# A change to a kernel

A Trainium2 kernel in Tile. Each change is traced through the code before it is run; then its result is given, and at the end why.

## The inputs

From the reference program:

~~~python
D_MODEL = 1024
BATCH = 1
SEQ = 256
DEPTH = 2
GRID_W = 64
CTX_LEN = 256
EPS = 1e-6
ROPE_THETA = 10000.0
Q_BLOCK = 128
LRU_WIDTH = 512
LRU_BLOCKS = 8
LRU_BLOCK = LRU_WIDTH // LRU_BLOCKS
CONV_W = 4
LRU_C = 8.0
MLA_HEADS = 8
MLA_Q_RANK = 256
MLA_KV_RANK = 128
MLA_NOPE = 64
MLA_ROPE = 32
MLA_V = 64
MLA_SCALE = (MLA_NOPE + MLA_ROPE) ** -0.5
GQA_HEADS = 8
GQA_KV_HEADS = 2
GQA_GROUP = GQA_HEADS // GQA_KV_HEADS
GQA_DIM = 64
GQA_SCALE = GQA_DIM ** -0.5
N_BRANCH = 3
BRANCH_W = 512
N_GROUPS = 4
EXPERTS_PER_GROUP = 8
N_EXPERTS = N_GROUPS * EXPERTS_PER_GROUP
TOP_K = 2
D_EXPERT = 256
KV_SIZES = (LRU_WIDTH, MLA_KV_RANK, MLA_ROPE, GQA_KV_HEADS * GQA_DIM, GQA_KV_HEADS * GQA_DIM)
Q_SIZES = (LRU_WIDTH, MLA_Q_RANK, GQA_HEADS * GQA_DIM, N_BRANCH * D_MODEL)
KV_SIDE = LRU_WIDTH + MLA_KV_RANK + MLA_ROPE + 2 * GQA_KV_HEADS * GQA_DIM
D_IN = KV_SIDE + LRU_WIDTH + MLA_Q_RANK + GQA_HEADS * GQA_DIM + N_BRANCH * D_MODEL
~~~

The reference program's inputs, by name, type and shape:

~~~text
x: float32 [1, 256, 1024]
c: float32 [1, 1024]
ctx: float32 [1, 256, 1024]
c_ctx: float32 [1024]
w_mod: float32 [2, 1024, 6144]
b_mod: float32 [2, 6144]
g_mix: float32 [2, 1024]
g_ffn: float32 [2, 1024]
w_in: float32 [2, 1024, 5280]
conv_w: float32 [2, 4, 512]
conv_b: float32 [2, 512]
lru_wa: float32 [2, 2, 8, 64, 64]
lru_ba: float32 [2, 2, 512]
lru_wi: float32 [2, 2, 8, 64, 64]
lru_bi: float32 [2, 2, 512]
lru_lambda: float32 [2, 2, 512]
mla_gq: float32 [2, 256]
mla_wuq: float32 [2, 256, 768]
mla_gkv: float32 [2, 128]
mla_wukv: float32 [2, 128, 1024]
gqa_gq: float32 [2, 64]
gqa_gk: float32 [2, 64]
w_branch: float32 [2, 3, 512, 1024]
w_out: float32 [2, 1024, 1024]
moe_wg: float32 [2, 1024, 4]
moe_bg: float32 [2, 4]
moe_we: float32 [2, 1024, 32]
moe_be: float32 [2, 32]
moe_w1: float32 [2, 32, 1024, 256]
moe_w3: float32 [2, 32, 1024, 256]
moe_w2: float32 [2, 32, 256, 1024]
g_final: float32 [1024]
~~~

## The kernel

This version passes the check below. Parts that the changes do not touch are left out, as marked.

~~~python
import math
import numpy as np
import concourse.bass as bass
import concourse.tile as tile
from concourse import mybir
F32 = mybir.dt.float32
F32R = mybir.dt.float32r
BF16 = mybir.dt.bfloat16
I32 = mybir.dt.int32
AF = mybir.ActivationFunctionType
ALU = mybir.AluOpType
AX = mybir.AxisListType.X
PSUM = bass.MemoryType.PSUM
D, SEQ, CTX, DEPTH = 1024, 256, 256, 2
EPS = 1e-6
CAP = 64
NE = 32
W_BLOCKS = [(0, 256), (256, 256), (512, 160), (672, 256), (928, 256), (1184, 256),
            (1440, 256), (1696, 256), (1952, 256)] + [(2208 + 256 * i, 256) for i in range(12)]
W_OFF = {}
_o = 0
for _c, _n in W_BLOCKS:
    W_OFF[_c] = (_o, _n)
    _o += 8 * _n
CI, CPM, CPG, CON, COH, CTR, CRT, CIO, CSL = 0, 128, 256, 384, 416, 448, 576, 1600, 1856
NC = 1872 + 32
SGM, SGF, SCW, SCB, SBA, SBI, SLM, SGQ, SGKV, SHQ, SHK, SBM, SBR, SWR = (
    0, 8, 16, 32, 36, 44, 52, 60, 62, 63, 64, 65, 113, 114)
NS = 114 + 8 * 36
class Net:
    def __init__(self, tc, ap, dbg=None):
        self.tc, self.nc, self.ap, self.dbg = tc, tc.nc, ap, dbg or {}
        self.fallback, self.nw, self.nc2 = True, 4, 49
    def ps(self, tag, shape=(128, 512), dt=F32, name=None):
        return self.pp.tile(list(shape), dt, tag=tag, name=name or "ps_" + tag)
    def c2(self, shape=(128, 512), dt=F32, name="c2"):
        return self.mx.tile(list(shape), dt, tag="c2", name=name)
    def c8(self, shape=(128, 4, 512), dt=F32, name="c8"):
        return self.mx.tile(list(shape), dt, tag="c8", name=name)
    def tiny(self, shape, dt=F32, name="ty"):
        return self.ty.tile(list(shape), dt, name=name)
    def dump(self, name, ap):
        if name in self.dbg:
            self.nc.sync.dma_start(self.dbg[name], ap)
    def mark(self, name, ins):
        if hasattr(self, "marks"):
            self.marks.append((name, ins.ins.name))
    def dumpi(self, name, i, ap):
        if name in self.dbg:
            self.nc.sync.dma_start(self.dbg[name][:, i, :], ap)
    def wblock(self, src, shape):
        t = self.wp.tile([128, 2048], F32, tag="w", name="wblk")
        n = int(np.prod(shape))
        v = t[:, :n]
        if len(shape) == 2:
            v = v.rearrange("p (a b) -> p a b", b=shape[1])
        self.nc.sync.dma_start(v, src)
        return v
    def win(self, l, c):
        off, n = W_OFF[c]
        return self.wblock(self.ap["w_in"][l, :, off:off + 8 * n].rearrange("p (k c) -> p k c", c=n), (8, n))
    def rsqrt(self, out, ms, shape):
        v = self.nc.vector
        y, t = out, self.tiny(shape, name="nt")
        v.tensor_scalar(y.bitcast(I32), ms.bitcast(I32), -0.5, 1597463007.0, op0=ALU.mult, op1=ALU.add)
        for _ in range(3):
            v.tensor_tensor(t, y, y, op=ALU.mult)
            v.scalar_tensor_tensor(t, t, -0.5, ms, op0=ALU.mult, op1=ALU.mult)
            v.scalar_tensor_tensor(y, t, 1.5, y, op0=ALU.add, op1=ALU.mult)
    def bcast_rows(self, ps, cols):
        for t, c in enumerate(cols):
            self.nc.tensor.transpose(ps[:, 128 * t:128 * t + 128], c, self.ident)
    def stat(self, p, j, off, T):
        sq = self.sqp.tile([128, 512], F32, tag="sq", name="sq")
        self.nc.scalar.activation(sq[:, :T], self.xT[:, j, off:off + T], AF.Square)
        q = j % 4
        self.nc.tensor.matmul(p[32 * q:32 * q + 32, :T], self.ones32, sq[:, :T], start=j < 4, stop=j >= 4)
    def rstd(self, p, T):
        nc, TT = self.nc, T // 128
        rows = self.sqp.tile([128, 512], F32, tag="rows", name="rows")
        nc.vector.tensor_copy(rows[:, :T], p[:, :T])
        pc = self.ps("t", (128, 4, 128))
        for t in range(TT):
            nc.tensor.transpose(pc[:, t, :], rows[:, 128 * t:128 * t + 128], self.ident)
        ss = self.tiny([128, TT], name="ss")
        nc.vector.reduce_sum(ss, pc[:, :TT, :].rearrange("p t (c r) -> p t c r", r=32)[:, :, :, 0], axis=AX)
        ms = self.tiny([128, TT], name="ms")
        nc.vector.tensor_scalar(ms, ss, 1.0 / D, EPS, op0=ALU.mult, op1=ALU.add)
        r = self.tiny([128, TT], name="rs")
        self.rsqrt(r, ms, [128, TT])
        return r
    def rstd_b(self, r, T):
        pb = self.ps("m")
        self.bcast_rows(pb, [r[:, t:t + 1].to_broadcast([128, 128]) for t in range(T // 128)])
        return pb
    def x_rstd(self, off, T):
        p = self.ps("m")
        for j in range(8):
            self.stat(p, j, off, T)
        return self.rstd_b(self.rstd(p, T), T)
    def norm_h(self, pb, off, T, G, SH, j, out):
        nc = self.nc
        xh = self.sqp.tile([128, 512], F32, tag="sq", name="xh")
        nc.vector.tensor_tensor(xh[:, :T], self.xT[:, j, off:off + T], pb[:, :T], op=ALU.mult)
        for s in range(T // 256):
            r = 1 - s if T == 512 else 0
            c = slice(256 * s, 256 * s + 256)
            nc.scalar.activation(out[:, c], xh[:, c], AF.Identity, bias=SH[:, j, r:r + 1], scale=G[:, j, r:r + 1])
    def split(self, src, hi, lo, eng=None):
        self.nc.scalar.activation(hi, src, AF.Copy)
        (eng or self.nc.vector).tensor_tensor(lo, src, hi.bitcast(F32), op=ALU.subtract)
    def wsplit(self, w, c0, nk, m=128, eng=None):
        t = self.mx.tile([128, 2, 8, 128], F32R, tag="sp", name="spl")
        hi, lo = t[:, 0, :nk, :m], t[:, 1, :nk, :m]
        self.split(w[:, :nk, c0:c0 + m], hi, lo, eng)
        return hi, lo
    def dense(self, p, w, x, cs, first=True, last=True, mark=None):
        hi, lo = w
        nk = len(x)
        for k in range(nk):
            xh, xl = x[k]
            i = self.nc.tensor.matmul(p, hi[:, k, :], xh[:, cs], start=first and k == 0, stop=False)
            if k == 0 and mark:
                self.mark(mark, i)
            self.nc.tensor.matmul(p, hi[:, k, :], xl[:, cs], start=False, stop=False)
            self.nc.tensor.matmul(p, lo[:, k, :], xh[:, cs], start=False, stop=last and k == nk - 1)
    def c2r(self, name="c2r"):
        return self.mx.tile([128, 512], F32R, tag="c2", name=name)
    def mod_steps(self, l, b):
        st = {}
        def step(k):
            if k == 0:
                st["p"] = self.ps("m")
            p = st["p"]
            w = self.wblock(self.ap["w_mod"][l, 128 * k:128 * k + 128, 2048 * b:2048 * b + 2048], (2048,))
            for c in range(4):
                self.nc.tensor.matmul(p[32 * c:32 * c + 32, :], self.csil[:, k, :], w[:, 512 * c:512 * c + 512],
                                      start=k == 0, stop=k == 7)
            if k == 7:
                self.mod_end(l, b, p)
        return [lambda k=k: step(k) for k in range(8)]
    def mod_end(self, l, b, p):
        nc = self.nc
        m = self.sqp.tile([128, 512], F32, tag="rows", name="mrow")
# ... lines 145 to 176 left out
    def gain(self, sc, g):
        for r in range(2):
            self.nc.vector.scalar_tensor_tensor(sc[:, :, r], sc[:, :, r], 1.0, g, op0=ALU.add, op1=ALU.mult)
    def proj(self, tag, w, c0, m, cs, hT, mark=None):
        p = self.ps(tag)
        self.dense(p[:m, cs], self.wsplit(w, c0, 8, m), hT, cs, mark=mark)
        return p
    def mixer(self, l, stat):
# ... lines 185 to 188 left out
        lo, Tq = (0, 512) if full else (256, 256)
        L, A = slice(lo, 512), slice(0, 512)
# ... lines 191 to 194 left out
        for j in range(8):
            f = self.c2(name="hf")
            self.norm_h(pb, 0, 512, M[:, 8:16, :], M[:, 0:8, :], j, f)
            hi, lw = self.c2r("hTh"), self.c2r("hTl")
            self.split(f, hi, lw, g if j % 2 else v)
            hT.append((hi, lw))
        bd = self.wblock(ap["lru_bd"][l].rearrange("p (a b) -> p a b", b=128), (16, 128))
        xc = []
        for i in range(4):
# ... lines 204 to 207 left out
            x = self.c2(name="xc")
# ... lines 209 to 216 left out
        wuq = self.mx.tile([128, 2, 768], F32, tag="wuq", name="wuq")
        nc.sync.dma_start(wuq, ap["mla_wuq"][l].rearrange("(k p) c -> p k c", p=128))
        wukv = self.mx.tile([128, 1024], F32, tag="wukv", name="wukv")
        nc.sync.dma_start(wukv, ap["mla_wukv"][l])
        sp = self.lru_sp[l]
        yr = []
        def lru(i2):
            T_, A_, G_ = {}, {}, {}
            for i in (2 * i2, 2 * i2 + 1):
                for d in range(2):
                    col = 4 * d + i
                    pr = self.ps("acc")
                    nc.tensor.matmul(pr, bd[:, (0 * 2 + d) * 4 + i, :], xc[i], start=True, stop=True)
                    pi = self.ps("acc")
                    nc.tensor.matmul(pi, bd[:, (1 * 2 + d) * 4 + i, :], xc[i], start=True, stop=True)
                    t, a, gg = self.c2(name="lt"), self.c2(name="la"), self.c2(name="lg")
                    c1 = slice(col, col + 1)
                    s.activation(t, pr, AF.Tanh, bias=self.hba[l][:, c1], scale=0.5)
                    s.activation(a, t, AF.Exp, bias=self.lru_sn[l][:, c1], scale=self.lru_sn[l][:, c1])
                    s.activation(t, t, AF.Tanh, bias=sp[:, c1], scale=sp[:, c1])
                    s.activation(gg, pi, AF.Tanh, bias=self.hbi[l][:, c1], scale=0.5)
                    v.scalar_tensor_tensor(gg, gg, 1.0, xc[i], op0=ALU.add, op1=ALU.mult)
                    T_[i, d], A_[i, d], G_[i, d] = t, a, gg
            for k, t in T_.items():
                s.activation(t, t, AF.Sqrt, scale=0.25)
            for i in (2 * i2, 2 * i2 + 1):
                for d in range(2):
                    t, a, gg = T_[i, d], A_[i, d], G_[i, d]
                    v.scalar_tensor_tensor(t, a, 1.0, t, op0=ALU.add, op1=ALU.mult)
                    g.tensor_tensor(gg, gg, t, op=ALU.mult)
                    h = t
                    if d == 0:
                        v.tensor_tensor_scan(h, a, gg, 0.0, op0=ALU.mult, op1=ALU.add)
                    else:
                        v.tensor_tensor_scan(h[:, 255::-1], a[:, 255::-1], gg[:, 255::-1], 0.0,
                                             op0=ALU.mult, op1=ALU.add)
                        v.tensor_tensor_scan(h[:, :255:-1], a[:, :255:-1], gg[:, :255:-1], h[:, 0:1],
                                             op0=ALU.mult, op1=ALU.add)
                y = self.c2(name="yr")
                g.tensor_tensor(y[:, L], T_[i, 0][:, L], T_[i, 1][:, L], op=ALU.add)
                yr.append(y)
        def sq_of(x, cs):
            q = self.sqp.tile([128, 512], F32, tag="sq", name="sqn")
            s.activation(q[:, cs], x[:, cs], AF.Square)
            return q
        def tok_major(rows, parts):
            pc = self.ps("t", (128, 4, 128))
            for t in range(4):
                n = parts(t)
                if n:
                    nc.tensor.transpose(pc[:, t, :n], rows[:n, 128 * t:128 * t + 128], self.ident[:n, :n])
            return pc
        def bc(cols, tt):
            pb = self.ps("m")
            for t in range(tt, 4):
                nc.tensor.transpose(pb[:, 128 * t:128 * t + 128], cols(t), self.ident)
            return pb
        def rope_in(x, n, perm, cs, sn):
            pr = self.ps("acc")
            nc.tensor.matmul(pr[:n, :256], perm[:n, :n], x[:n, 256:], start=True, stop=True)
            a = self.c2(name="ra")
            v.tensor_tensor(a[:n, :256], pr[:n, :256], sn[:n], op=ALU.mult)
            g.tensor_tensor(x[:n, 256:], x[:n, 256:], cs[:n], op=ALU.mult)
            g.tensor_tensor(x[:n, 256:], x[:n, 256:], a[:n, :256], op=ALU.add)
        w = self.win(l, 512)
        p = self.proj("acc", w, 0, 128, A, hT, "ckv")
        ckv = self.c2(name="ckv")
        v.tensor_copy(ckv, p)
        lru(0)
        p = self.proj("acc", w, 128, 32, A, hT)
        kr = self.c2(name="kr")
        v.tensor_copy(kr[:32], p[:32])
        w = self.win(l, 1440)
        cq = [self.c2(name="cq") for _ in range(2)]
# ... lines 291 to 300 left out
        rows = self.sqp.tile([128, 512], F32, tag="rows", name="rows")
# ... lines 302 to 319 left out
        for i in range(4):
# ... lines 321 to 323 left out
            a, x = self.c2(name="ga"), self.c2(name="gx")
            s.activation(x[:, L], p[:, L], AF.Copy)
            s.activation(a[:, L], p[:, L], AF.Square)
            g.tensor_scalar(a[:, L], a[:, L], 0.044715, 1.0, op0=ALU.mult, op1=ALU.add)
# ... lines 328 to 330 left out
            v.scalar_tensor_tensor(a[:, L], a[:, L], 0.5, yr[i][:, L], op0=ALU.mult, op1=ALU.mult)
            self.dumpi(f"yr{l}", i, a)
            hi, lw = self.c2r("y0h"), self.c2r("y0l")
            self.split(a[:, L], hi[:, L], lw[:, L])
            y0.append((hi, lw))
        V = [self.c2(name="V") for _ in range(4)]
        for t in range(4):
            p = self.ps("acc")
            nc.tensor.matmul(p, ckv[:, 128 * t:128 * t + 128], wukv[:, 512:], start=True, stop=True)
            s.activation(V[t], p, AF.Copy)
        qr = []
        for i in range(2):
            p = self.ps("acc")
            for k in range(2):
                nc.tensor.matmul(p[:, L], wuq[:, k, 512 + 128 * i:640 + 128 * i], cq[k][:, L],
                                 start=k == 0, stop=k == 1)
            q = self.c2(name="qr")
            v.tensor_copy(q[:, L], p[:, L])
            qr.append(q)
        for i in range(2):
            rope_in(qr[i], 128, self.permM, self.cosM, self.sinM)
        zT = [None] * 8
        zs = [None] * 8
        st = {}
        def merge(b, j, y):
            if j % 2 == 0:
                st["m"] = self.win(l, 2208 + 1024 * b + 128 * j)
            if j % 4 == 0:
                st["b"] = self.wblock(ap["w_branch"][l, b, :, 512 * (j // 4):512 * (j // 4) + 512]
                                      .rearrange("(k p) c -> p k c", p=128), (4, 512))
            pm = self.proj("acc", st["m"], 128 * (j % 2), 128, L, hT, f"mg{b}.{j}")
            gt = self.c2(name="gt")
            s.activation(gt[:, L], pm[:, L], AF.Tanh, scale=0.5)
            pp = self.ps("acc")
            self.dense(pp[:, L], self.wsplit(st["b"], 128 * (j % 4), 4), y, L)
            if b == 0:
                zT[j] = self.c2(name="zT")
                v.scalar_tensor_tensor(zT[j][:, L], gt[:, L], 1.0, pp[:, L], op0=ALU.add, op1=ALU.mult)
                return
            v.scalar_tensor_tensor(gt[:, L], gt[:, L], 1.0, pp[:, L], op0=ALU.add, op1=ALU.mult)
            g.tensor_tensor(zT[j][:, L], zT[j][:, L], gt[:, L], op=ALU.add)
            if b == 2:
                hi, lw = self.c2r("zh"), self.c2r("zl")
                self.split(zT[j][:, L], hi[:, L], lw[:, L])
                zs[j] = (hi, lw)
        def softmax(pS, n):
            nb = self.tiny([128, 1], name="nb")
            v.reduce_max(nb, pS[:, :n], axis=AX, negate=True)
            P = self.c2(name="P")
            sm_ = self.tiny([128, 1], name="sm")
            s.activation(P[:, :n], pS[:, :n], AF.Exp, bias=nb, accum_out=sm_)
            r = self.tiny([128, 1], name="r")
            v.reciprocal(r, sm_)
            v.tensor_scalar(P[:, :n], P[:, :n], r, None, op0=ALU.mult)
            return P
        def attend_head(kT, qT, vcols, po, half):
            for st in range(t0 // 2, 2):
                nk = 256 * (st + 1)
                Ps = []
                for qt in range(2):
                    pS = self.ps("s")
                    a = 256 * st + 128 * qt
                    nc.tensor.matmul(pS[:, :nk], qT[:, a:a + 128], kT[:, :nk], start=True, stop=True)
                    Ps.append(softmax(pS, nk))
                for c2 in range(nk // 256):
                    pt = self.ps("t", (128, 2, 256))
                    for cc in range(2):
                        for qt in range(2):
                            c = 2 * c2 + cc
                            nc.tensor.transpose(pt[:, cc, 128 * qt:128 * qt + 128], Ps[qt][:, 128 * c:128 * c + 128],
                                                self.ident)
                    PT = self.c2((128, 2, 256), name="PT")
                    s.activation(PT, pt, AF.Copy)
                    for cc in range(2):
                        c = 2 * c2 + cc
                        nc.tensor.matmul(po[64 * half:64 * half + 64, 256 * st:256 * st + 256], vcols(c), PT[:, cc, :],
                                         start=c == 0, stop=c == nk // 128 - 1)
        def y_split(po, nm, i):
            hi, lw = self.c2r("yh"), self.c2r("yl")
            self.split(po[:, L], hi[:, L], lw[:, L])
            return hi, lw
        mods = self.mod_steps(0, 1) + self.mod_steps(0, 2) if full else []
        steps = [(0, j) for j in range(8)]
        def fill(y, n, nm):
            for _ in range(n):
                b, j = steps.pop(0)
                merge(b, j, y)
                for _ in range(nm):
                    if mods:
                        mods.pop(0)()
        y1 = []
        for i in range(4):
            QT = [self.c2(name="QT") for _ in range(2)]
            KT = [self.c2(name="KT") for _ in range(2)]
            p = self.ps("acc")
            for k in range(2):
                nc.tensor.matmul(p[:, L], wuq[:, k, 128 * i:128 * i + 128], cq[k][:, L], start=k == 0, stop=k == 1)
            p2 = self.ps("acc")
            nc.tensor.matmul(p2, wukv[:, 128 * i:128 * i + 128], ckv, start=True, stop=True)
            for hh in range(2):
                s.activation(QT[hh][0:64, L], p[64 * hh:64 * hh + 64, L], AF.Copy)
                h4 = (2 * i + hh) % 4
                g.tensor_copy(QT[hh][64:96, L], qr[i // 2][32 * h4:32 * h4 + 32, L])
                v.tensor_copy(KT[hh][0:64, :], p2[64 * hh:64 * hh + 64, :])
                g.tensor_copy(KT[hh][64:96, :], kr[:32, :])
            po = self.ps("o")
            for hh in range(2):
                h = 2 * i + hh
                attend_head(KT[hh][:96], QT[hh][:96], lambda c: V[c][:, 64 * h:64 * h + 64], po, hh)
            y1.append(y_split(po, "ym", i))
            fill(y0, (2, 3, 2, 1)[i], 2)
        w = self.win(l, 672)
        p = self.proj("acc", w, 0, 128, A, hT, "gk")
        gk = self.c2(name="gk")
        v.tensor_copy(gk, p)
        p = self.proj("acc", w, 128, 128, A, hT)
        gvT = self.c2(name="gvT")
        v.tensor_copy(gvT, p)
        gq = [self.c2(name="gq") for _ in range(4)]
        for i in range(4):
# ... lines 451 to 459 left out
        rows = self.sqp.tile([128, 512], F32, tag="rows", name="rows")
# ... lines 461 to 467 left out
        rows = self.sqp.tile([128, 512], F32, tag="rows", name="rows")
# ... lines 469 to 475 left out
        def head_bc(c, tt):
            ex = self.c2((128, 4, 128), name="ex")
            g.tensor_copy(ex[:, tt:].rearrange("p t (a b) -> p t a b", b=64),
                          rs[:, tt:, c:c + 2, None].to_broadcast([128, 4 - tt, 2, 64]))
            return bc(lambda t: ex[:, t], tt)
        pb = head_bc(8, 0)
        v.scalar_tensor_tensor(gk, gk, sm[:, SHK:SHK + 1], pb, op0=ALU.mult, op1=ALU.mult)
        rope_in(gk, 128, self.permG, self.cosG, self.sinG)
        gkd = [self.c2(name="gkd") for _ in range(2)]
        for kv in range(2):
# ... lines 486 to 488 left out
        for t in range(4):
            nc.tensor.transpose(pv_[:, t, :], gvT[:, 128 * t:128 * t + 128], self.ident)
        gv = self.c2((128, 4, 128), name="gv")
        s.activation(gv, pv_, AF.Copy)
        for i in range(4):
            pb = head_bc(2 * i, t0)
# ... lines 495 to 501 left out
        y2 = []
        for i in range(4):
            po = self.ps("o")
            for hh in range(2):
                kv = i // 2
                attend_head(gkd[kv][64 * hh:64 * hh + 64], gq[i][64 * hh:64 * hh + 64],
                            lambda c: gv[:, c, 64 * kv:64 * kv + 64], po, hh)
            y2.append(y_split(po, "yg", i))
            fill(y1, 2, 2)
        steps += [(2, j) for j in range(8)]
        fill(y2, 8, 2)
        for m in mods:
            m()
# ... lines 515 to 517 left out
        def tail(j):
            self.stat(pst, j, x2, T2)
            for r in range(T2 // 256):
                nc.tensor.matmul(prt[:36, 256 * r:256 * r + 256], self.wrg[l][:, 1 - r if T2 == 512 else 0, j, :],
                                 self.xT[:, j, x2 + 256 * r:x2 + 256 * r + 256], start=j + r == 0, stop=j == 7,
                                 skip_group_check=True)
# ... lines 524 to 533 left out
    def residual(self, j, p, plo, T, xlo, G):
        for s in range(T // 256):
            x = self.xT[:, j, xlo + 256 * s:xlo + 256 * s + 256]
            r = 1 if xlo + 256 * s < 256 else 0
            self.nc.vector.scalar_tensor_tensor(x, p[:, plo + 256 * s:plo + 256 * s + 256], G[:, j, r:r + 1], x,
                                                op0=ALU.mult, op1=ALU.add)
    def route(self, l, p, rs, T):
        nc = self.nc
        v, s, g = nc.vector, nc.scalar, nc.gpsimd
        TT = T // 128
        lt = self.sqp.tile([128, 512], F32, tag="rows", name="lgT")
# ... lines 545 to 554 left out
        def b(x, n):
            return x[:, :, None].to_broadcast([128, TT, n])
        def io(n):
            return self.iota[:, None, :n].to_broadcast([128, TT, n])
        def first(eq, n, nm):
            cand = self.tiny([128, TT, n], name=nm + "c")
            v.scalar_tensor_tensor(cand, eq, -64.0, io(n), op0=ALU.mult, op1=ALU.add)
            i = self.tiny([128, TT], name=nm + "i")
            v.tensor_reduce(i, cand, axis=AX, op=ALU.min)
            oh = self.tiny([128, TT, n], name=nm + "o")
            v.tensor_tensor(oh, cand, b(i, n), op=ALU.is_equal)
            return i, oh
# ... lines 567 to 596 left out
        i2, _ = first(eq2, 8, "b")
        kp = self.mo.tile([128, 4, TT], F32, tag="kp", name="kp")
# ... lines 599 to 605 left out
        ek = self.mo.tile([128, 2, TT], F32, tag="ek", name="ek")
# ... lines 607 to 614 left out
        pr = self.ps("o", (128, 16, 32))
# ... lines 616 to 620 left out
        rk = self.mo.tile([128, 2, TT], F32, tag="rk", name="rk")
# ... lines 622 to 627 left out
        mci = self.mo.tile([128, 1], I32, tag="mci", name="mci")
        v.tensor_scalar(mci, mc, -0.498, None, op0=ALU.add)
        return kp, ek, rk, mci
    def keys(self, kp, ek, rk, T):
# ... lines 632 to 640 left out
        kr = self.mo.tile([128, 4, 512], F32, tag="krow", name="krow")
# ... lines 642 to 646 left out
    def experts(self, l, T, xlo, hh, kp, krow):
        nc = self.nc
        v, s, g = nc.vector, nc.scalar, nc.gpsimd
        TT = T // 128
        GF = self.modT[l][:, 40:48, :]
        ap = self.ap
        XG, W, H, CB, OB = {}, {}, {}, {}, {}
        def load(P):
            def blk(n, e, k):
                return self.wblock(ap[n][l, e].rearrange("(p k) f -> p k f", k=k), (k, 2048 // k))
            es = (2 * P, 2 * P + 1)
            W[P] = [[blk(n, e, k) for e in es] for n, k in (("moe_w1", 8), ("moe_w3", 8), ("moe_w2", 2))]
        def gather(q):
            kq = self.tiny([128, 2, TT], name="kq")
            v.tensor_scalar(kq, kp[:, 0:2, :], float(-256 * q), None, op0=ALU.add)
            G = self.mo.tile([128, 4, 256], F32R, tag="G", name="G", bufs=2)
# ... lines 663 to 666 left out
            xg = self.mo.tile([128, 8, 256], F32, tag="xg", name="xg", bufs=2)
            for j2 in range(4):
                p = self.ps("acc", (128, 2, 256))
# ... lines 670 to 679 left out
        def combiner(P):
            sid = self.sid[:, P:P + 1]
            Cp = self.mo.tile([128, 512], F32R, tag="C", name="C", bufs=4)
# ... lines 683 to 686 left out
            for k in range(2):
                junk = self.mo.tile([128, 512], F32, tag="junk", name="junk", bufs=1)
# ... lines 689 to 693 left out
        def up(P):
# ... lines 695 to 705 left out
            th = self.mo.tile([128, 256], F32, tag="th", name="th", bufs=2)
            s.activation(th, ph[:, 0, :], AF.Tanh, scale=0.5)
            v.scalar_tensor_tensor(th, th, 1.0, ph[:, 0, :], op0=ALU.add, op1=ALU.mult)
            he = self.mo.tile([128, 256], F32, tag="he", name="he", bufs=2)
            v.scalar_tensor_tensor(he, th, CB[P][1], ph[:, 1, :], op0=ALU.mult, op1=ALU.mult)
            H[P] = he
        def down(P):
# ... lines 713 to 717 left out
            hT = self.mo.tile([128, 2, 128], F32, tag="heT", name="heT", bufs=2)
            v.tensor_copy(hT, pt)
            ob = [self.mo.tile([128, 1024], F32R, tag="ob", name="ob", bufs=6) for _ in range(2)]
# ... lines 721 to 729 left out
        def combine(q):
            o = [OB.pop(2 * q), OB.pop(2 * q + 1)]
            c = [CB.pop(2 * q), CB.pop(2 * q + 1)]
            for j in range(8):
                p = self.ps("acc")
                n = 0
                for i in range(2):
                    for part in range(2):
                        nc.tensor.matmul(p[:, :T], o[i][part][:, 128 * j:128 * j + 128], c[i][0][:, :T],
                                         start=n == 0, stop=n == 3)
                        n += 1
                self.residual(j, p, 0, T, xlo, GF)
        for P in range(16):
# ... lines 743 to 758 left out
    def moe(self, l, pst, prt):
        nc, tc = self.nc, self.tc
        v, s = nc.vector, nc.scalar
        T = 512 if l == 0 else 256
        xlo = 512 - T
        TT = T // 128
        M = self.modT[l]
        rs = self.rstd(pst, T)
        kp, ek, rk, mci = self.route(l, prt, rs, T)
        pb = self.rstd_b(rs, T)
        hh = [self.mo.tile([128, TT, 8, 128], F32R, tag=f"hh{i}", name=f"hh{i}") for i in range(2)]
        for j4 in range(2):
            hb = [self.mo.tile([128, 2, 512], F32, tag="ob", name="hT2", bufs=6) for _ in range(2)]
            hT = [hb[j // 2][:, j % 2, :T] for j in range(4)]
            for j in range(4):
                self.norm_h(pb, xlo, T, M[:, 32:40, :], M[:, 24:32, :], 4 * j4 + j, hT[j])
            for t in range(TT):
                p = self.ps("acc", (128, 4, 16, 8))
                for jj in range(4):
                    nc.tensor.transpose(p[:, jj], hT[jj][:, 128 * t:128 * t + 128], self.ident)
                dst = [h[:, t, :, 64 * j4:64 * j4 + 64] for h in hh]
                self.split(p.rearrange("p j a k -> p k (j a)"), dst[0], dst[1])
        krow = self.keys(kp, ek, rk, T)
        self.experts(l, T, xlo, hh, kp, krow)
        if self.fallback:
            n = nc.values_load(mci[0:1, 0:1], min_val=0, max_val=8)
            with tc.If(n > 1):
                with tc.For_i(1, n, 1):
                    v.tensor_scalar(rk, rk, float(-CAP), None, op0=ALU.add)
                    krow2 = self.keys(kp, ek, rk, T)
                    self.experts(l, T, xlo, hh, kp, krow2)
    def build(self):
# ... lines 791 to 794 left out
        with es:
            cp = es.enter_context(tc.tile_pool(name="cp", bufs=1))
            self.ty = es.enter_context(tc.tile_pool(name="ty", bufs=2))
            self.sqp = es.enter_context(tc.tile_pool(name="sqp", bufs=2))
            self.wp = es.enter_context(tc.tile_pool(name="wp", bufs=self.nw))
            self.pp = es.enter_context(tc.tile_pool(name="pp", bufs=1, space=PSUM))
            _t = self.pp.tile
            nb = {"acc": 3, "s": 2, "t": 1, "o": 1, "m": 1}
            self.pp = type("PP", (), {"tile": staticmethod(lambda sh, dt, tag, name: _t(sh, dt, tag=tag, name=name, bufs=nb[tag]))})
            cst = cp.tile([128, NC], F32, name="cst")
            nc.scalar.dma_start(cst, ap["consts"])
            self.small = []
            for l in range(DEPTH):
                t = cp.tile([128, NS], F32, name=f"small{l}")
                nc.scalar.dma_start(t, ap["small"][l])
                self.small.append(t)
            cin = cp.tile([128, 24], F32, name="cin")
# ... lines 812 to 820 left out
            self.tri = cp.tile([128, 128], BF16, name="tri")
            v.tensor_copy(self.tri, cst[:, CTR:CTR + 128])
            self.onesb = cp.tile([128, 128], BF16, name="onesb")
            v.memset(self.onesb, 1.0)
            self.gfin = cin[:, 16:24]
            th = cp.tile([128, 16], F32, name="cth")
            s.activation(th, cin[:, 0:16], AF.Tanh, scale=0.5)
            v.scalar_tensor_tensor(th, th, 1.0, cin[:, 0:16], op0=ALU.add, op1=ALU.mult)
            self.csil = cp.tile([128, 8, 32], F32, name="csil")
# ... lines 830 to 832 left out
            self.modT = [cp.tile([128, 48, 2], F32, name=f"modT{l}") for l in range(DEPTH)]
            self.wrg = [cp.tile([128, 2 - l, 8, 36], F32, name=f"wrg{l}") for l in range(DEPTH)]
            self.rrow = [cp.tile([128, 2, 36], F32, name=f"rrow{l}") for l in range(DEPTH)]
# ... lines 836 to 838 left out
            self.xT = cp.tile([128, 8, 512], F32, name="xT")
            with tc.tile_pool(name="xin", bufs=1) as xp:
                xs = xp.tile([128, 4, 1024], F32, name="xs")
# ... lines 842 to 844 left out
                    p = self.ps("acc", (128, 4, 128))
# ... lines 846 to 850 left out
            for l in range(DEPTH):
                with tc.tile_pool(name="mx", bufs=1) as mx:
                    mt = mx.tile
                    nbm = {"c2": self.nc2, "sp": 2, "wuq": 1, "wukv": 1}
# ... lines 855 to 861 left out
                with tc.tile_pool(name="mo", bufs=1) as mo:
                    self.mo = mo
                    self.moe(l, pst, prt)
                self.dump(f"xe{l}", self.xT)
            with tc.tile_pool(name="fin", bufs=1) as fp:
                pb = self.x_rstd(256, 256)
                ot = fp.tile([128, 2, 1024], F32, name="ot")
                for j in range(8):
                    xn = fp.tile([128, 256], F32, tag="xn", name="xn", bufs=2)
                    v.scalar_tensor_tensor(xn, self.xT[:, j, 256:], self.gfin[:, j:j + 1], pb[:, :256],
                                           op0=ALU.mult, op1=ALU.mult)
                    p = self.ps("acc", (128, 2, 128))
# ... lines 874 to 878 left out
    def prep_cols(self, cp, l):
# ... lines 880 to 883 left out
        a = cp.tile([128, 8], F32, name=f"la{l}")
        v.tensor_scalar(a, lam, -1.0, None, op0=ALU.mult)
        v.tensor_tensor(a, a, lam, op=ALU.min)
        e = cp.tile([128, 8], F32, name=f"le{l}")
        s.activation(e, a, AF.Exp)
        d = cp.tile([128, 8], F32, name=f"ld{l}")
# ... lines 890 to 893 left out
        acc = cp.tile([128, 8], F32, name=f"lc{l}")
# ... lines 895 to 899 left out
        v.tensor_tensor(acc, acc, e, op=ALU.mult)
        m = cp.tile([128, 8], F32, name=f"lm{l}")
        v.tensor_scalar(m, lam, -1.0, 0.0, op0=ALU.mult, op1=ALU.max)
        v.scalar_tensor_tensor(acc, acc, 2.0, m, op0=ALU.mult, op1=ALU.add)
        sp = cp.tile([128, 8], F32, name=f"lsp{l}")
        v.tensor_scalar(sp, acc, 2.0, None, op0=ALU.mult)
        self.lru_sp.append(sp)
        sn = cp.tile([128, 8], F32, name=f"lsn{l}")
        v.tensor_scalar(sn, acc, -4.0, None, op0=ALU.mult)
        self.lru_sn.append(sn)
        hb = cp.tile([128, 16], F32, name=f"hb{l}")
# ... lines 911 to 913 left out
        gq = cp.tile([128, 3], F32, name=f"gqs{l}")
# ... lines 915 to 917 left out
def _rope(n, rot):
    f32 = np.float32
    rows = n // 64
    row = np.repeat(np.arange(rows), 64).astype(f32)
    col = np.tile(np.arange(64), rows).astype(f32)
    q = rot // 4
    fr = (f32(10000.0) ** (-np.arange(q, dtype=f32) / f32(q))).astype(f32)
    ang = np.concatenate([row[:, None] * fr, col[:, None] * fr], -1)
    return np.cos(ang).astype(f32), np.sin(ang).astype(f32)
# ... lines 927 to 941 left out
        cs, sn = _rope(SEQ, rot)
# ... lines 943 to 948 left out
def _cols(a):
    a = np.asarray(a)
    return a.reshape(-1, 128).T
def prepare(I):
    I = {k: np.asarray(a) for k, a in I.items()}
# ... lines 954 to 982 left out
        for gi, nm in enumerate(("lru_wa", "lru_wi")):
# ... lines 984 to 1001 left out
def kernel(**inputs):
    import concourse.bacc as _bacc
    from concourse.bass_utils import run_bass_kernel_spmd as _run
    ins = prepare(inputs)
    nc = _bacc.Bacc("TRN2", target_bir_lowering=False, num_devices=1)
    ap = {k: nc.dram_tensor(k, a.shape, mybir.dt.from_np(a.dtype), kind="ExternalInput").ap() for k, a in ins.items()}
    ap["out"] = nc.dram_tensor("out_0_dram", (1, SEQ, D), F32, kind="ExternalOutput").ap()
    with tile.TileContext(nc) as tc:
        net = Net(tc, ap)
        net.build()
    r = _run(nc, [ins], core_ids=[0])
    return r.results[0]["out_0_dram"]
~~~

## The check

Each version is built for the chip and then run in the instruction-level simulator with its race detector on. The run must end, and the outputs must be finite and agree with the reference within bounds. A version can fail by a data race, a semaphore race, a deadlock, NaN or inf, wrong values, a read of memory that it has not written, or a refusal by the build. The simulator fills memory that was never written with NaN and refuses most reads of bytes that still belong to an earlier tile. Tile gives a tile its slot at its first write; tiles of one tag take their slots in the order in which the code first writes them, while other ready work may be reordered; a deadlock over slots is found when the kernel is built.

## Change 1, to the kernel above

~~~diff
--- before.py
+++ after.py
@@ -30,13 +30,9 @@
 class Net:
     def __init__(self, tc, ap, dbg=None):
         self.tc, self.nc, self.ap, self.dbg = tc, tc.nc, ap, dbg or {}
-        self.fallback, self.nw, self.nc2 = True, 4, 49
+        self.fallback, self.nw, self.na = True, 3, 21
     def ps(self, tag, shape=(128, 512), dt=F32, name=None):
         return self.pp.tile(list(shape), dt, tag=tag, name=name or "ps_" + tag)
-    def c2(self, shape=(128, 512), dt=F32, name="c2"):
-        return self.mx.tile(list(shape), dt, tag="c2", name=name)
-    def c8(self, shape=(128, 4, 512), dt=F32, name="c8"):
-        return self.mx.tile(list(shape), dt, tag="c8", name=name)
     def tiny(self, shape, dt=F32, name="ty"):
         return self.ty.tile(list(shape), dt, name=name)
     def dump(self, name, ap):
@@ -110,27 +106,29 @@
         self.nc.scalar.activation(hi, src, AF.Copy)
         (eng or self.nc.vector).tensor_tensor(lo, src, hi.bitcast(F32), op=ALU.subtract)
     def wsplit(self, w, c0, nk, m=128, eng=None):
-        t = self.mx.tile([128, 2, 8, 128], F32R, tag="sp", name="spl")
-        hi, lo = t[:, 0, :nk, :m], t[:, 1, :nk, :m]
-        self.split(w[:, :nk, c0:c0 + m], hi, lo, eng)
-        return hi, lo
+        parts = []
+        for k0 in range(0, nk, 4):
+            t = self.mx.tile([128, 2, 4, 128], F32R, tag="sp", name="spl")
+            hi, lo = t[:, 0, :, :m], t[:, 1, :, :m]
+            self.split(w[:, k0:k0 + 4, c0:c0 + m], hi, lo, eng)
+            parts += [(hi[:, k], lo[:, k]) for k in range(4)]
+        return parts
     def dense(self, p, w, x, cs, first=True, last=True, mark=None):
-        hi, lo = w
         nk = len(x)
         for k in range(nk):
-            xh, xl = x[k]
-            i = self.nc.tensor.matmul(p, hi[:, k, :], xh[:, cs], start=first and k == 0, stop=False)
+            (hi, lo), (xh, xl) = w[k], x[k]
+            i = self.nc.tensor.matmul(p, hi, xh[:, cs], start=first and k == 0, stop=False)
             if k == 0 and mark:
                 self.mark(mark, i)
-            self.nc.tensor.matmul(p, hi[:, k, :], xl[:, cs], start=False, stop=False)
-            self.nc.tensor.matmul(p, lo[:, k, :], xh[:, cs], start=False, stop=last and k == nk - 1)
-    def c2r(self, name="c2r"):
-        return self.mx.tile([128, 512], F32R, tag="c2", name=name)
+            self.nc.tensor.matmul(p, hi, xl[:, cs], start=False, stop=False)
+            self.nc.tensor.matmul(p, lo, xh[:, cs], start=False, stop=last and k == nk - 1)
+    def gr(self, tag, name, dt=F32, shape=(128, 512)):
+        return self.mx.tile(list(shape), dt, tag=tag, name=name)
     def mod_steps(self, l, b):
         st = {}
         def step(k):
             if k == 0:
-                st["p"] = self.ps("m")
+                st["p"] = self.ps("d")
             p = st["p"]
             w = self.wblock(self.ap["w_mod"][l, 128 * k:128 * k + 128, 2048 * b:2048 * b + 2048], (2048,))
             for c in range(4):
@@ -193,9 +191,9 @@
         pb = self.rstd_b(self.rstd(stat, 512), 512)
         hT = []
         for j in range(8):
-            f = self.c2(name="hf")
+            f = self.sqp.tile([128, 512], F32, tag="sq", name="hf")
             self.norm_h(pb, 0, 512, M[:, 8:16, :], M[:, 0:8, :], j, f)
-            hi, lw = self.c2r("hTh"), self.c2r("hTl")
+            hi, lw = self.gr("h", "hTh", F32R), self.gr("h", "hTl", F32R)
             self.split(f, hi, lw, g if j % 2 else v)
             hT.append((hi, lw))
         bd = self.wblock(ap["lru_bd"][l].rearrange("p (a b) -> p a b", b=128), (16, 128))
@@ -205,7 +203,7 @@
                 w = self.win(l, 128 * i)
             p = self.proj("acc", w, 128 * (i % 2), 128, A, hT, f"xr{i}")
             pv = p.rearrange("p (a b) -> p a b", b=256)
-            x = self.c2(name="xc")
+            x = self.gr("a", "xc")
             xv = x.rearrange("p (a b) -> p a b", b=256)
             cw = [sm[:, SCW + 4 * i + j:SCW + 4 * i + j + 1] for j in range(4)]
             s.activation(xv, pv, AF.Identity, bias=sm[:, SCB + i:SCB + i + 1], scale=cw[2])
@@ -225,11 +223,11 @@
             for i in (2 * i2, 2 * i2 + 1):
                 for d in range(2):
                     col = 4 * d + i
-                    pr = self.ps("acc")
+                    pr = self.ps("s")
                     nc.tensor.matmul(pr, bd[:, (0 * 2 + d) * 4 + i, :], xc[i], start=True, stop=True)
-                    pi = self.ps("acc")
+                    pi = self.ps("s")
                     nc.tensor.matmul(pi, bd[:, (1 * 2 + d) * 4 + i, :], xc[i], start=True, stop=True)
-                    t, a, gg = self.c2(name="lt"), self.c2(name="la"), self.c2(name="lg")
+                    t, a, gg = self.gr("a", "lt"), self.gr("a", "la"), self.gr("a", "lg")
                     c1 = slice(col, col + 1)
                     s.activation(t, pr, AF.Tanh, bias=self.hba[l][:, c1], scale=0.5)
                     s.activation(a, t, AF.Exp, bias=self.lru_sn[l][:, c1], scale=self.lru_sn[l][:, c1])
@@ -252,7 +250,7 @@
                                              op0=ALU.mult, op1=ALU.add)
                         v.tensor_tensor_scan(h[:, :255:-1], a[:, :255:-1], gg[:, :255:-1], h[:, 0:1],
                                              op0=ALU.mult, op1=ALU.add)
-                y = self.c2(name="yr")
+                y = self.gr("a", "yr")
                 g.tensor_tensor(y[:, L], T_[i, 0][:, L], T_[i, 1][:, L], op=ALU.add)
                 yr.append(y)
         def sq_of(x, cs):
@@ -272,22 +270,22 @@
                 nc.tensor.transpose(pb[:, 128 * t:128 * t + 128], cols(t), self.ident)
             return pb
         def rope_in(x, n, perm, cs, sn):
-            pr = self.ps("acc")
+            pr = self.ps("m")
             nc.tensor.matmul(pr[:n, :256], perm[:n, :n], x[:n, 256:], start=True, stop=True)
-            a = self.c2(name="ra")
+            a = self.gr("a", "ra")
             v.tensor_tensor(a[:n, :256], pr[:n, :256], sn[:n], op=ALU.mult)
             g.tensor_tensor(x[:n, 256:], x[:n, 256:], cs[:n], op=ALU.mult)
             g.tensor_tensor(x[:n, 256:], x[:n, 256:], a[:n, :256], op=ALU.add)
         w = self.win(l, 512)
         p = self.proj("acc", w, 0, 128, A, hT, "ckv")
-        ckv = self.c2(name="ckv")
+        ckv = self.gr("a", "ckv")
         v.tensor_copy(ckv, p)
         lru(0)
         p = self.proj("acc", w, 128, 32, A, hT)
-        kr = self.c2(name="kr")
+        kr = self.gr("a", "kr")
         v.tensor_copy(kr[:32], p[:32])
         w = self.win(l, 1440)
-        cq = [self.c2(name="cq") for _ in range(2)]
+        cq = [self.gr("a", "cq") for _ in range(2)]
         for i in range(2):
             p = self.proj("acc", w, 128 * i, 128, L, hT)
             v.tensor_copy(cq[i][:, L], p[:, L])
@@ -321,7 +319,7 @@
             if i % 2 == 0:
                 w = self.win(l, 928 + 128 * i)
             p = self.proj("acc", w, 128 * (i % 2), 128, L, hT)
-            a, x = self.c2(name="ga"), self.c2(name="gx")
+            a, x = self.gr("gt", "ga"), self.gr("gt", "gx")
             s.activation(x[:, L], p[:, L], AF.Copy)
             s.activation(a[:, L], p[:, L], AF.Square)
             g.tensor_scalar(a[:, L], a[:, L], 0.044715, 1.0, op0=ALU.mult, op1=ALU.add)
@@ -330,25 +328,9 @@
             v.scalar_tensor_tensor(a[:, L], a[:, L], 1.0, x[:, L], op0=ALU.add, op1=ALU.mult)
             v.scalar_tensor_tensor(a[:, L], a[:, L], 0.5, yr[i][:, L], op0=ALU.mult, op1=ALU.mult)
             self.dumpi(f"yr{l}", i, a)
-            hi, lw = self.c2r("y0h"), self.c2r("y0l")
+            hi, lw = self.gr("y", "yh", F32R), self.gr("y", "yl", F32R)
             self.split(a[:, L], hi[:, L], lw[:, L])
             y0.append((hi, lw))
-        V = [self.c2(name="V") for _ in range(4)]
-        for t in range(4):
-            p = self.ps("acc")
-            nc.tensor.matmul(p, ckv[:, 128 * t:128 * t + 128], wukv[:, 512:], start=True, stop=True)
-            s.activation(V[t], p, AF.Copy)
-        qr = []
-        for i in range(2):
-            p = self.ps("acc")
-            for k in range(2):
-                nc.tensor.matmul(p[:, L], wuq[:, k, 512 + 128 * i:640 + 128 * i], cq[k][:, L],
-                                 start=k == 0, stop=k == 1)
-            q = self.c2(name="qr")
-            v.tensor_copy(q[:, L], p[:, L])
-            qr.append(q)
-        for i in range(2):
-            rope_in(qr[i], 128, self.permM, self.cosM, self.sinM)
         zT = [None] * 8
         zs = [None] * 8
         st = {}
@@ -359,24 +341,24 @@
                 st["b"] = self.wblock(ap["w_branch"][l, b, :, 512 * (j // 4):512 * (j // 4) + 512]
                                       .rearrange("(k p) c -> p k c", p=128), (4, 512))
             pm = self.proj("acc", st["m"], 128 * (j % 2), 128, L, hT, f"mg{b}.{j}")
-            gt = self.c2(name="gt")
+            gt = self.gr("gt", "gt")
             s.activation(gt[:, L], pm[:, L], AF.Tanh, scale=0.5)
             pp = self.ps("acc")
             self.dense(pp[:, L], self.wsplit(st["b"], 128 * (j % 4), 4), y, L)
             if b == 0:
-                zT[j] = self.c2(name="zT")
+                zT[j] = self.gr("z", "zT")
                 v.scalar_tensor_tensor(zT[j][:, L], gt[:, L], 1.0, pp[:, L], op0=ALU.add, op1=ALU.mult)
                 return
             v.scalar_tensor_tensor(gt[:, L], gt[:, L], 1.0, pp[:, L], op0=ALU.add, op1=ALU.mult)
             g.tensor_tensor(zT[j][:, L], zT[j][:, L], gt[:, L], op=ALU.add)
             if b == 2:
-                hi, lw = self.c2r("zh"), self.c2r("zl")
+                hi, lw = self.gr("a", "zh", F32R), self.gr("a", "zl", F32R)
                 self.split(zT[j][:, L], hi[:, L], lw[:, L])
                 zs[j] = (hi, lw)
         def softmax(pS, n):
             nb = self.tiny([128, 1], name="nb")
             v.reduce_max(nb, pS[:, :n], axis=AX, negate=True)
-            P = self.c2(name="P")
+            P = self.gr("a", "P")
             sm_ = self.tiny([128, 1], name="sm")
             s.activation(P[:, :n], pS[:, :n], AF.Exp, bias=nb, accum_out=sm_)
             r = self.tiny([128, 1], name="r")
@@ -399,16 +381,24 @@
                             c = 2 * c2 + cc
                             nc.tensor.transpose(pt[:, cc, 128 * qt:128 * qt + 128], Ps[qt][:, 128 * c:128 * c + 128],
                                                 self.ident)
-                    PT = self.c2((128, 2, 256), name="PT")
+                    PT = self.gr("a", "PT", F32, (128, 2, 256))
                     s.activation(PT, pt, AF.Copy)
                     for cc in range(2):
                         c = 2 * c2 + cc
                         nc.tensor.matmul(po[64 * half:64 * half + 64, 256 * st:256 * st + 256], vcols(c), PT[:, cc, :],
                                          start=c == 0, stop=c == nk // 128 - 1)
-        def y_split(po, nm, i):
-            hi, lw = self.c2r("yh"), self.c2r("yl")
-            self.split(po[:, L], hi[:, L], lw[:, L])
-            return hi, lw
+        def y_out(po, nm, i):
+            y = self.gr("a", "y")
+            v.tensor_copy(y[:, L], po[:, L])
+            self.dumpi(f"{nm}{l}", i, y)
+            return y
+        def y_split(ys):
+            out = []
+            for y in ys:
+                hi, lw = self.gr("y", "yh", F32R), self.gr("y", "yl", F32R)
+                self.split(y[:, L], hi[:, L], lw[:, L])
+                out.append((hi, lw))
+            return out
         mods = self.mod_steps(0, 1) + self.mod_steps(0, 2) if full else []
         steps = [(0, j) for j in range(8)]
         def fill(y, n, nm):
@@ -420,33 +410,48 @@
                         mods.pop(0)()
         y1 = []
         for i in range(4):
-            QT = [self.c2(name="QT") for _ in range(2)]
-            KT = [self.c2(name="KT") for _ in range(2)]
-            p = self.ps("acc")
+            if i % 2 == 0:
+                p = self.ps("m")
+                for k in range(2):
+                    nc.tensor.matmul(p[:, L], wuq[:, k, 512 + 64 * i:640 + 64 * i], cq[k][:, L],
+                                     start=k == 0, stop=k == 1)
+                qr = self.gr("a", "qr")
+                v.tensor_copy(qr[:, L], p[:, L])
+                rope_in(qr, 128, self.permM, self.cosM, self.sinM)
+            V = self.gr("a", "V", F32, (128, 4, 128))
+            p = self.ps("m", (128, 4, 128))
+            for t in range(4):
+                nc.tensor.matmul(p[:, t, :], ckv[:, 128 * t:128 * t + 128], wukv[:, 512 + 128 * i:640 + 128 * i],
+                                 start=True, stop=True)
+            s.activation(V, p, AF.Copy)
+            QT = [self.gr("a", "QT") for _ in range(2)]
+            KT = [self.gr("a", "KT") for _ in range(2)]
+            p = self.ps("m")
             for k in range(2):
                 nc.tensor.matmul(p[:, L], wuq[:, k, 128 * i:128 * i + 128], cq[k][:, L], start=k == 0, stop=k == 1)
-            p2 = self.ps("acc")
+            p2 = self.ps("m")
             nc.tensor.matmul(p2, wukv[:, 128 * i:128 * i + 128], ckv, start=True, stop=True)
             for hh in range(2):
                 s.activation(QT[hh][0:64, L], p[64 * hh:64 * hh + 64, L], AF.Copy)
                 h4 = (2 * i + hh) % 4
-                g.tensor_copy(QT[hh][64:96, L], qr[i // 2][32 * h4:32 * h4 + 32, L])
+                g.tensor_copy(QT[hh][64:96, L], qr[32 * h4:32 * h4 + 32, L])
                 v.tensor_copy(KT[hh][0:64, :], p2[64 * hh:64 * hh + 64, :])
                 g.tensor_copy(KT[hh][64:96, :], kr[:32, :])
             po = self.ps("o")
             for hh in range(2):
                 h = 2 * i + hh
-                attend_head(KT[hh][:96], QT[hh][:96], lambda c: V[c][:, 64 * h:64 * h + 64], po, hh)
-            y1.append(y_split(po, "ym", i))
+                attend_head(KT[hh][:96], QT[hh][:96], lambda c: V[:, c, 64 * hh:64 * hh + 64], po, hh)
+            y1.append(y_out(po, "ym", i))
             fill(y0, (2, 3, 2, 1)[i], 2)
+        y1 = y_split(y1)
         w = self.win(l, 672)
         p = self.proj("acc", w, 0, 128, A, hT, "gk")
-        gk = self.c2(name="gk")
+        gk = self.gr("a", "gk")
         v.tensor_copy(gk, p)
         p = self.proj("acc", w, 128, 128, A, hT)
-        gvT = self.c2(name="gvT")
+        gvT = self.gr("a", "gvT")
         v.tensor_copy(gvT, p)
-        gq = [self.c2(name="gq") for _ in range(4)]
+        gq = [self.gr("a", "gq") for _ in range(4)]
         for i in range(4):
             if i % 2 == 0:
                 w = self.win(l, 1696 + 128 * i)
@@ -474,21 +479,21 @@
         rs = self.tiny([128, 4, 10], name="qrs")
         self.rsqrt(rs, ms, [128, 4, 10])
         def head_bc(c, tt):
-            ex = self.c2((128, 4, 128), name="ex")
+            ex = self.gr("a", "ex", F32, (128, 4, 128))
             g.tensor_copy(ex[:, tt:].rearrange("p t (a b) -> p t a b", b=64),
                           rs[:, tt:, c:c + 2, None].to_broadcast([128, 4 - tt, 2, 64]))
             return bc(lambda t: ex[:, t], tt)
         pb = head_bc(8, 0)
         v.scalar_tensor_tensor(gk, gk, sm[:, SHK:SHK + 1], pb, op0=ALU.mult, op1=ALU.mult)
         rope_in(gk, 128, self.permG, self.cosG, self.sinG)
-        gkd = [self.c2(name="gkd") for _ in range(2)]
+        gkd = [self.gr("a", "gkd") for _ in range(2)]
         for kv in range(2):
             for hh in range(2):
                 g.tensor_copy(gkd[kv][64 * hh:64 * hh + 64, :], gk[64 * kv:64 * kv + 64, :])
         pv_ = self.ps("t", (128, 4, 128))
         for t in range(4):
             nc.tensor.transpose(pv_[:, t, :], gvT[:, 128 * t:128 * t + 128], self.ident)
-        gv = self.c2((128, 4, 128), name="gv")
+        gv = self.gr("a", "gv", F32, (128, 4, 128))
         s.activation(gv, pv_, AF.Copy)
         for i in range(4):
             pb = head_bc(2 * i, t0)
@@ -506,8 +511,9 @@
                 kv = i // 2
                 attend_head(gkd[kv][64 * hh:64 * hh + 64], gq[i][64 * hh:64 * hh + 64],
                             lambda c: gv[:, c, 64 * kv:64 * kv + 64], po, hh)
-            y2.append(y_split(po, "yg", i))
+            y2.append(y_out(po, "yg", i))
             fill(y1, 2, 2)
+        y2 = y_split(y2)
         steps += [(2, j) for j in range(8)]
         fill(y2, 8, 2)
         for m in mods:
@@ -799,7 +805,7 @@
             self.wp = es.enter_context(tc.tile_pool(name="wp", bufs=self.nw))
             self.pp = es.enter_context(tc.tile_pool(name="pp", bufs=1, space=PSUM))
             _t = self.pp.tile
-            nb = {"acc": 3, "s": 2, "t": 1, "o": 1, "m": 1}
+            nb = {"acc": 2, "s": 2, "t": 1, "o": 1, "m": 1, "d": 1}
             self.pp = type("PP", (), {"tile": staticmethod(lambda sh, dt, tag, name: _t(sh, dt, tag=tag, name=name, bufs=nb[tag]))})
             cst = cp.tile([128, NC], F32, name="cst")
             nc.scalar.dma_start(cst, ap["consts"])
@@ -851,7 +857,7 @@
             for l in range(DEPTH):
                 with tc.tile_pool(name="mx", bufs=1) as mx:
                     mt = mx.tile
-                    nbm = {"c2": self.nc2, "sp": 2, "wuq": 1, "wukv": 1}
+                    nbm = {"h": 16, "y": 8, "z": 8, "a": self.na, "gt": 2, "sp": 3, "wuq": 1, "wukv": 1}
                     self.mx = type("MX", (), {"tile": staticmethod(
                         lambda sh, dt, tag, name, bufs=None: mt(sh, dt, tag=tag, name=name, bufs=nbm[tag]))})
                     pst = self.ps("m")
~~~

### Trace

1. The diff, hunk by hunk.
   - `__init__`: weight slots go from 4 to 3; `nc2` is replaced by `na` = 21; `c2`, `c8` and `c2r` are removed, `gr` is added.
   - `wsplit`/`dense`: one [128,2,8,128] tile becomes one [128,2,4,128] tile per four k, returned as a list of (hi, lo).
   - `mod_steps`: its PSUM tag moves from "m" to "d".
   - `hf` moves to `sqp` tag "sq"; hT goes to "h".
   - LRU PSUM goes to "s"; `rope_in` PSUM goes to "m".
   - Mixer tiles go to "a", "gt", "y" and "z".
   - V and qr move inside the MLA head loop, where their PSUM, and that of `p` and `p2`, is tag "m".
   - `y_out` stores y unsplit; `y_split` runs once per branch.
   - PSUM counts become acc 2, s 2, t 1, o 1, m 1, d 1; SBUF counts become h 16, y 8, z 8, a 21, gt 2, sp 3.

2. Space. PSUM: 2+2+1+1+1+1 = 8 banks, and the Trainium skill gives 8 banks of 2 KiB per partition. SBUF per partition: 49 tiles of 2 KiB become 16+8+8+21+2 = 55, +12 KiB; "sp" goes from 2×8 to 3×4 KiB, −4; "w" goes from 4×8 to 3×8, −8. The net is zero.

3. `wsplit` indices. For nk=8, k0 = 0 and 4 give eight pairs; for nk=4, one tile gives four. `hi[:, k]` is [128,m], and m=32 for kr still works through `:m`. `proj` holds two "sp" tiles and the branch one, within three slots.

4. "sq" with two slots. Does `hf` block on `xh`? First writes run xh0, f0, xh1, f1. xh1 takes xh0's slot once both halves of f0 are written, and f1 takes f0's after its split. Each release depends on earlier work only, so this closes.

5. "a" with 21 slots, at its fullest. If `lru(1)`, whose call is in a left-out line, follows cq: xc2, xc3, ckv, yr0, yr1, kr, cq×2 make 8; twelve lt/la/lg make 20; yr2 comes after la and lg of i=2 are read, and yr3 after the i=2 tiles are read. It fits. At the end zh/zl need 16, with y2 and the attention tiles already read.

6. "y" with 8 slots. y0 fills all eight. The fills of y0 run 2+3+2+1 = 8 merges, so y0 is finished before `y_split(y1)`. Four fills of 2 use up y1 before `y_split(y2)`. zT uses eight "z" slots.

7. "w" with 3 slots in the merges: `st["m"]`, `st["b"]` and one mod block make three. In `experts`, six blocks per pair pass through three slots; the order in which `up` uses them is left out.

8. `mod_steps` on "d": p lives from k=0 to k=7, and nothing printed elsewhere uses "d". The second series starts after `mod_end` of the first. Keeping it apart from "m" helps, since "m" is now used between the fills.

9. V and qr values. Even i gives `512 + 64 * i` = 512 and 640, the two former blocks. V columns 512+128i with `64 * hh` equal the former 64h. Four start=True matmuls share one bank on disjoint columns; a start clears bits and not data, and each group is a single matmul, so the values hold.

10. "m" with one slot, first trip i=0. qr's p is read by `v.tensor_copy(qr[:, L], p[:, L])` before `rope_in` takes "m"; pr is read by the multiply into ra; V's p is read by `s.activation(V, p, AF.Copy)`. Each is read before the next "m" tile is written in code.

11. The next pair differs: `p = self.ps("m")` is filled by two matmuls, then `p2 = self.ps("m")` is filled by `nc.tensor.matmul(p2, wukv[...], ckv, ...)` before any read of p. With one slot, the p2 matmul waits for p's release. Who reads p? `s.activation(QT[hh][0:64, L], p[64 * hh:64 * hh + 64, L], AF.Copy)`, for hh=0 and for hh=1. Both depend on p and not on p2, so reordered work might let them go ahead.

12. Does a slot order stop that? QT and KT share tag "a". First writes in code order are QT0 (from p, hh=0), KT0 (`v.tensor_copy(KT[hh][0:64, :], p2[...])`), QT1 (from p, hh=1), KT1. The `tile()` order QT0, QT1, KT0, KT1 does not matter, because the slot comes at first write. Tiles of one tag are first written in code order, so QT1's first write must follow KT0's.

13. The cycle:
    - KT0's first write reads p2, so it needs the p2 matmul.
    - The p2 matmul needs the only "m" slot, held by p.
    - p is released only after its last reader, the hh=1 activation into QT1.
    - That activation is QT1's first write, which comes after KT0's first write.

    Free "a" slots do not help, since the order binds and not the count. At this point "a" holds ckv, kr, cq×2, qr, V and a few others, far below 21.

14. Is there an escape? `g.tensor_copy(KT[hh][64:96, :], kr[:32, :])` also writes KT0 and needs only kr. Were it scheduled ahead of the copy from p2, KT0 would take its slot early; would QT1 then follow and p be released? In code, though, the copy from p2 comes first and is KT0's first write, which QT1's must follow. This leaves some doubt. Before the change p and p2 had "acc" with three slots, so no such wait existed.

15. The other pairs on one-slot tags. `head_bc`'s pb is read before `rope_in` takes "m" for gk. Lines 302 to 319 and 495 to 501 are left out, so a pb held across a `rope_in` there cannot be checked. In LRU, pr and pi use "s", which has two slots; pr's readers write lt and la, and pi's writes lg, all in code order, so nothing waits backwards.

16. Weighing. Space, indices, lifetimes in "a", "y", "z" and "sp", and PSUM accumulation all hold on the printed lines. The one fault is in the first MLA head trip: p and p2 on a one-slot tag, with the readers of p interleaved with first writes that need p2. It lies in the slot order and so would be met while the kernel is built, before any value is computed. The forecast is a deadlock over slots; the remaining doubt is the early kr copy of step 14.

Verdict before the run: it deadlocks (chance of passing: 17 in 100).

### Result

The version deadlocked.

~~~text
DeadlockException: Deadlock detected!
Tile ps_m_1104 (needed by I-1105, InstMatmult from kernel.py::433) is waiting for a slot of tag 'm' of pool 'pp' (bufs=1); all of that tag's slots are held by ps_m_1101.
Tile wblk_2790 (needed by I-2791, InstDMACopy from kernel.py::53) is waiting for a slot of tag 'w' of pool 'wp' (bufs=3); all of that tag's slots are held by wblk_2389, wblk_2455, wblk_2788.
Tile ps_acc_2391 (needed by I-2398, InstMatmult from kernel.py::120) is waiting for a slot of tag 'acc' of pool 'pp' (bufs=2); all of that tag's slots are held by ps_acc_2319, ps_acc_2352.
Tile spl_2427 (needed by I-2428, InstActivation from kernel.py::106) is waiting for a slot of tag 'sp' of pool 'mx' (bufs=3); all of that tag's slots are held by spl_2392, spl_2395, spl_2424.
If the tiles on a line above must be live at the same time, raise bufs= for their tag or give some of them another tag.
  line 1015, in kernel: with tile.TileContext(nc) as tc:
~~~

## Trying a fix

Steps 11 to 13 found this fault: ps_m_1101 is p, ps_m_1104 is p2, and line 433 is the p2 matmul. The waits on w, acc and sp follow from it. A repair must finish both reads of p before p2 is written; reordering does so without another bank.

~~~diff
--- before.py
+++ after.py
@@ -430,10 +430,11 @@
             for k in range(2):
                 nc.tensor.matmul(p[:, L], wuq[:, k, 128 * i:128 * i + 128], cq[k][:, L], start=k == 0, stop=k == 1)
-            p2 = self.ps("m")
-            nc.tensor.matmul(p2, wukv[:, 128 * i:128 * i + 128], ckv, start=True, stop=True)
             for hh in range(2):
                 s.activation(QT[hh][0:64, L], p[64 * hh:64 * hh + 64, L], AF.Copy)
                 h4 = (2 * i + hh) % 4
                 g.tensor_copy(QT[hh][64:96, L], qr[32 * h4:32 * h4 + 32, L])
+            p2 = self.ps("m")
+            nc.tensor.matmul(p2, wukv[:, 128 * i:128 * i + 128], ckv, start=True, stop=True)
+            for hh in range(2):
                 v.tensor_copy(KT[hh][0:64, :], p2[64 * hh:64 * hh + 64, :])
                 g.tensor_copy(KT[hh][64:96, :], kr[:32, :])
~~~

Both readers of p now come before p2, and the first writes on "a" run QT0, QT1, KT0, KT1, so p is released without needing p2. Slot counts, PSUM banks and SBUF space stay as they were, and so do the values. The risk is a second fault that the first one hid: pb held across a rope_in in lines 495 to 501, or the three weight slots and two acc slots in the left-out lines of experts. Passing is the likelier outcome. Chance of passing: 82 in 100.

The patched version passed the check.

The run confirms that the cycle is gone and that the messages on "w", "acc" and "sp" were not separate faults; the patched version was not run on a chip. The patch cures the fault and keeps every slot count of the change. The try's "must" holds only while p and p2 share one slot: with p2 on a slot of its own, as on "acc" before the change, p2 could be written before the reads of p are done. It gives up no overlap that the single "m" slot allowed: the p2 matmul had to wait for both reads of p anyway. The forecast's risks lay in left-out lines, and neither stopped the build.

## Why change 1 failed

The check's statement gives the rule: a tile takes its slot at its first write, and tiles of one tag are first written in code order. So where a reader of a one-slot tile makes a first write, that first write must not come after another first write of the same tag that needs the next tile on that slot. Before the change p and p2 were both on "acc" with three slots, so p2 did not have to wait for p.

On a chip. The build stops while the instructions are being ordered, so no program exists and nothing reaches a chip.

The trace in hindsight. The forecast was right, and steps 11 to 13 decided it.

Step 15 is false in "pr's readers write lt and la": `s.activation(t, pr, ...)` is the one reader of `pr`, and `la` is made from `t`. The finding does not rest on it.

Step 14's doubt, whether an early copy from `kr` would let p be released, is settled: the build stopped. Step 5 guessed where `lru(1)` stands, and steps 7 and 15 leave left-out lines open. The first message does not test them, but the patched version passed the check with the same slot counts.

To carry over. When PSUM tiles are moved to a tag with one slot, list the readers of the first tile and the first writes those readers make. If such a first write must follow, on its own tag, one that needs the second tile, the slots deadlock.
